# A change to a kernel

A Trainium2 kernel in raw Bass. Each change is traced through the code before it is run; then its result is given, and at the end why.

## The inputs

From the reference program:

~~~python
D_MODEL = 1024
BATCH = 1
SEQ = 256
DEPTH = 2
GRID_W = 64
CTX_LEN = 256
N_MIXERS = 2
N_HEADS = 16
N_KV_HEADS = 4
HEAD_DIM = D_MODEL // N_HEADS
GROUP = N_HEADS // N_KV_HEADS
Q_DIM = N_HEADS * HEAD_DIM
KV_DIM = N_KV_HEADS * HEAD_DIM
WINDOW = 128
BLOCK = 128
ROPE_THETA = 10000.0
ROPE_QUARTER = HEAD_DIM // 4
CONV_WIDTH = 3
D_FF = 2816
N_MOD = 9
RMS_EPS = 1e-6
NEG_INF = -1e30
HALF_STEP = 0.5
DEPTH_2 = 1
HEAD_DIM_2 = 64
ROPE_DIM = HEAD_DIM_2 // 4
ROPE_THETA_2 = 500000.0
NORM_EPS = 1e-6
ATTN_SCALE = HEAD_DIM_2 ** -0.5
NSA_HEADS = 8
NSA_GROUPS = 2
NSA_REP = NSA_HEADS // NSA_GROUPS
CMP_LEN = 32
CMP_STRIDE = 16
CMP_HIDDEN = 256
SEL_BLOCK = 64
SEL_TOPN = 8
WINDOW_2 = 512
WIN_QBLOCK = 128
NSA_QCHUNK = 64
MOBA_HEADS = 8
MOBA_BLOCK = 256
MOBA_TOPK = 3
MOBA_QCHUNK = 16
PAD_MULT = 256
D_FF_2 = ((-(-8 * D_MODEL // 3)) + 255) // 256 * 256
PLE_DIM = 256
IN_COLS = sum(IN_SPLITS)
IN_CUTS = tuple(int(c) for c in np.cumsum(IN_SPLITS)[:-1])
def setup_inputs(seed=0):
    out = dict(first_inputs(seed))
    for name, value in second_inputs(seed + 1).items():
        if name != "x":
            out[name + "_2"] = value
    return out
def setup_inputs(seed=0):
    import zlib
    import numpy as np
    out = dict(_drawn_inputs(seed))
    spreads = {}
    factors = {'attn_sink': 8.0,
     'nsa_q_gain_2': 7.18,
     'nsa_kc_gain_2': 8.0,
     'nsa_ks_gain_2': 8.0,
     'nsa_kw_gain_2': 8.0,
     'nsa_pe_k_2': 8.0,
     'nsa_pe_v_2': 3.951,
     'moba_q_gain_2': 7.178,
     'moba_k_gain_2': 8.0,
     'g_ple_2': 3.98}
    for name, (base, spread) in spreads.items():
        noise = np.random.default_rng([zlib.crc32(name.encode()), seed]).standard_normal(out[name].shape)
        drawn = base * np.exp(spread * noise) if base else spread * noise
        out[name] = __import__('jax').numpy.asarray(drawn.astype(out[name].dtype))
    for name, factor in factors.items():
        out[name] = (out[name] * factor).astype(out[name].dtype)
    return out
~~~

## The kernel

This version passes the check below. Parts that the changes do not touch are left out, as marked.

~~~python
from collections import namedtuple
from contextlib import ExitStack
import concourse.bass as bass
from concourse import mybir
F32 = mybir.dt.float32
F32R = mybir.dt.float32r
I32 = mybir.dt.int32
ALU = mybir.AluOpType
ACT = mybir.ActivationFunctionType
P = 128
D = 1024
NC = D // P
S = 256
T2 = 2 * S
D_FF = 2816
FFN_HALVES = (10, 12)
HID = max(FFN_HALVES)
assert sum(FFN_HALVES) * P == D_FF
N_MOD = 9
# ... lines 20 to 26 left out
PI_SAFE = 3.1415925
PARTS = ((0, 0), (0, 1), (1, 0))
N_FIRST = 2 * NC
N_MODS = 2 * N_MOD * NC
NT = 14
# ... lines 32 to 38 stand in the diff
    def phase(name, ul, elems, src=None, at=0, cols=COLS[X]):
        first[name] = len(units)
        for n in ul:
            units.append(Unit(name, n, src or name, at + n, elems, cols))
    def ffn(f, gu, dn):
        n0, n1 = FFN_HALVES
        if f < 3:
            k = APART[f]
            phase(f"gu{f}ax", range(k), UNIT, gu)
            phase(f"gu{f}az", range(k), UNIT, gu, cols=COLS[Z])
            phase(f"gu{f}a", range(k, n0), UNIT, gu, cols=BOTH)
            phase(f"dn{f}a", range(NC), n0 * P, dn + "a", cols=BOTH)
            phase(f"gu{f}b", range(n1), UNIT, gu, n0, BOTH)
            phase(f"dn{f}bx", range(NC), n1 * P, dn + "b")
            phase(f"dn{f}bz", range(NC), n1 * P, dn + "b", cols=COLS[Z])
        else:
            phase(f"gu{f}a", range(n0), UNIT, gu)
            phase(f"dn{f}a", range(NC), n0 * P, dn + "a")
            phase(f"gu{f}b", range(n1), UNIT, gu, n0)
            phase(f"dn{f}b", range(NC), n1 * P, dn + "b")
# ... lines 59 to 66 left out
    phase("attn_kvx", range(2), UNIT, "attn_kv")
    phase("attn_q", range(NC // 2), UNIT)
    phase("attn_kvz", range(2), UNIT, "attn_kv", cols=COLS[Z])
    phase("attn_o", range(NC // 2), UNIT)
    ffn(3, "gu11", "dn11")
    phase("w_in_a", range(8), UNIT)
    phase("w_in_b", range(2), UNIT)
    phase("w_in_c", range(2), UNIT)
    phase("w_in_d", range(8), UNIT)
    phase("w_up", range(4), UNIT)
    phase("w_out", range(4), UNIT)
    ffn(4, "gu2", "dn2")
    phase("ple_gate", range(4), UNIT)
    phase("ple_proj", range(1), UNIT)
    return units, first
UNITS, FIRST = weight_units()
COUNT = {name: sum(u.phase == name for u in UNITS) for name in FIRST}
def phase_units(*names):
    return [u for name in names for u in range(FIRST[name], FIRST[name] + COUNT[name])]
def numbered(units, start=0):
# ... lines 87 to 93 stand in the diff
assert made == N_MODS
def mods_by(u):
    return sum(len(g) for v, g in MOD_OF.items() if v < u)
GU = [f"gu{f}{h}" for f in range(5) for h in "ab"] + [f"gu{f}a{s}" for f in range(3) for s in "xz"]
GATED = numbered(sorted(phase_units("conv_cux", "conv_cuz", *GU)))
HALVED = numbered(sorted(phase_units("conv_b", *GU)))
CONV = numbered(phase_units("conv_cux", "conv_cuz"))
def halves_by(tile, *names):
    return max(HALVED[u] + 1 for u in phase_units(*[n for n in names if n in FIRST]) if UNITS[u].ul == tile)
def sum_out(o):
    return 2 * o + 1
def sum_in(i):
    return 2 * i if i < 7 else i + 6
def build(nc, t, out, vec_at):
    pe, dve, act, sp, pool = nc.tensor, nc.vector, nc.scalar, nc.sync, nc.gpsimd
# ... lines 109 to 111 left out
    def sem(name):
        return nc.alloc_semaphore(name)
# ... lines 114 to 126 left out
    tok = sb("tok", [P, 9])
    stats = sb("stats", [P, 5, 64])
    y = sb("y", [P, NC, T2])
    mod_raw = [sb(f"mod_raw{j}", [P, D]) for j in range(2)]
    mod_sb = sb("mod_sb", [P, N_MODS, 2])
    cond = sb("cond", [P, NC, 2])
    ab = sb("ab", [P, 2, NC, 2])
    ps_g = mem.enter_context(nc.psum_tensor("ps_g", [P, 4, 512], F32))
    ps_s = mem.enter_context(nc.psum_tensor("ps_s", [P, 4, 512], F32))
# ... lines 136 to 139 left out
    h1 = [sb(f"h{j}", [P, NC, T2], F32R, b1) for j in range(2)]
    wide = sb("wide", [P, 2, 2, S + 2], F32, b1)
    cond_b = sb("cond_b", [P, 2, D], F32, b1)
    early1 = ExitStack()
    w_scale = [y[:].rearrange("p a (b n) -> p (a b) n", n=P).rearrange("p (m k) n -> p m k n", m=4),
               sb("w_scale", [P, 4, NC, P], F32, early1)[:]]
    w_shift = sb("w_shift", [P, NC, D], F32, early1)
# ... lines 147 to 153 left out
    hid1 = [sb(f"hid{j}", [P, HID, T2], F32R, b1) for j in range(2)]
# ... lines 155 to 177 left out
    b_mod = vecs[:, vec_at["b_mod"]:vec_at["b_mod"] + 2 * N_MODS].rearrange("p (m s) -> p m s", s=2)
    dump = ps_s[:, 2:4, :].rearrange("p a n -> p (a n)")
# ... lines 180 to 198 left out
    def mod_at(layer, k):
        a = (layer * N_MOD + k) * NC
        return mod_sb[:, a:a + NC, :]
    def g_at(layer, n):
        a = vec_at["norm_g"] + (layer * 6 + n) * 2 * NC
        return vecs[:, a:a + 2 * NC].rearrange("p (c s) -> p c s", s=2)
    def compress_w(kv, jp):
        if kv == 1:
            return yt[:, jp, :]
        if jp < 8:
            return x[:, jp, S:T2]
        return mod_raw[(jp - 8) // 4][:, S * (jp % 4):S * (jp % 4) + S]
    IN = [(0, 0, 0), (0, 3, 2), (0, 6, 4), (1, 0, 0), (1, 3, 2), (1, 6, 4)]
    IN2 = {6: "g_mix", 7: "g_ffn", 8: "g_ple"}
    OUT = [(0, 2, 1, 0.5), (0, 5, 3, 1.0), (0, 8, 5, 0.5), (1, 2, 1, 0.5), (1, 5, 3, 1.0), (1, 8, 5, 0.5)]
    def stream_of(u):
        return Z if UNITS[u].cols == COLS[Z] else X
    def slot(p, s):
        return pair_slots[p % 2][:, :, COLS[s]]
# ... lines 218 to 224 stand in the diff
        "outz": ("v01", "23", "Vab", "cd", ""),
        "kvq": ("v", "01", "23", "V", "ab", "cd", ""),
    }
    Item = namedtuple("Item", "q k n mask sink neg_sink weight v tile half qt first last open close")
    items1, items2 = [], []
    for tile in range(NC):
        for half in range(2):
            head = (tile // 4) * 8 + half * 4 + tile % 4
            kvh = head // 4
            for qt in range(2):
                rws = slice(half * HD, (half + 1) * HD)
                items1.append(Item(
                    q1[rws, tile, qt * P:(qt + 1) * P], k1[rws, kvh // 2, :], T2, band[:, qt, :],
# ... lines 238 to 240 left out
    for tile in range(4):
        for half in range(2):
            head = half * 4 + tile
            rws = slice(half * HD, (half + 1) * HD)
            for qt in range(2):
# ... lines 246 to 251 left out
                for b, (kt_, vc_) in enumerate(((12, 0), (13, P))):
# ... lines 253 to 255 left out
    for j in range(4):
        for half in range(2):
            rws = slice(half * HD, (half + 1) * HD)
# ... lines 259 to 267 left out
        for it in items:
            closed.append(n)
            n += it.close
        return Attention(items, hid, b, kept, closed)
    att1 = attention_plan(items1, hid1, 0, 0)
# ... lines 273 to 279 stand in the diff
    cond_in = sem("cond_in")
    scale_in = [sem(f"scale_in{j}") for j in range(2)]
    shift_in = [sem(f"shift_in{j}") for j in range(NC)]
    raw_in = [sem(f"raw_in{j}") for j in range(2)]
    mod_in = [sem(f"mod_in{j}") for j in range(2)]
    hi_made, lo_made = sem("hi_made"), sem("lo_made")
# ... lines 286 to 292 stand in the diff
        [sem(f"{n}_{s}") for s in "xz"]
        for n in ("sq_made", "sq_added", "sums_done", "var_made", "std_made", "rstd_made", "spread"))
    ab_made = sem("ab_made")
    n_mult, n_shift, n_high, n_low, o_scaled, o_mult, o_added = (
        [sem(f"{n}_{s}") for s in "xz"]
        for n in ("n_mult", "n_shift", "n_high", "n_low", "o_scaled", "o_mult", "o_added"))
    conv_mid = sem("conv_mid")
    conv_step = sem("conv_step")
    pads_made = sem("pads_made")
    rot_turned, rot_made, rot_step = sem("rot_turned"), sem("rot_made"), sem("rot_step")
    neg_made = sem("neg_made")
    i_scores, i_top, i_max, i_exp, i_total, i_sum, i_normed, i_turned, i_copied, i_out, i_half, i_kept, i_sink = (
        sem(n) for n in ("i_scores", "i_top", "i_max", "i_exp", "i_total", "i_sum", "i_normed", "i_turned", "i_copied",
                         "i_out", "i_half", "i_kept", "i_sink"))
    gn_hi, gn_lo = sem("gn_hi"), sem("gn_lo")
    flat_made = sem("flat_made")
    angle_step, sines_made = sem("angle_step"), sem("sines_made")
    br_logits, br_sig, br_turned, br_copied, br_made = (
        sem(n) for n in ("br_logits", "br_sig", "br_turned", "br_copied", "br_made"))
    r_square, r_summed, r_var, r_std, r_rows, r_spread, r_normed = (
        sem(n) for n in ("r_square", "r_summed", "r_var", "r_std", "r_rows", "r_spread", "r_normed"))
    r_swapped, r_cos, r_sin, r_rotated = (sem(n) for n in ("r_swapped", "r_cos", "r_sin", "r_rotated"))
    c_first, c_hidden, c_turned, c_hid_c, c_second = (
        sem(n) for n in ("c_first", "c_hidden", "c_turned", "c_hid_c", "c_second"))
    kc_copied, vc_copied, kc_squared, kc_summed, kc_var, kc_std, kc_step, kc_swapped, kc_made = (
        sem(n) for n in ("kc_copied", "vc_copied", "kc_squared", "kc_summed", "kc_var", "kc_std", "kc_step",
                         "kc_swapped", "kc_made"))
    merge_a, merge_sum, merge_hi, merge_lo = (sem(n) for n in ("merge_a", "merge_sum", "merge_hi", "merge_lo"))
    p_hi, p_lo = sem("p_hi"), sem("p_lo")
    pair_done, pair_mult, pair_added = sem("pair_done"), sem("pair_mult"), sem("pair_added")
    def sync_program():
        for dst, src in ((vecs[:], t["vecs"]), (mats[:], t["mats"]), (swap2[:], t["swap2"])):
            sp.dma_start(dst, src).then_inc(consts_in, 16)
        sp.dma_start(cond_b[:], t["cond"].partition_broadcast(P)).then_inc(cond_in, 16)
# ... lines 327 to 342 stand in the diff
                sp.dma_start(mod_raw[g % 2][:], t["w_mod"][g]).then_inc(mod_in[g % 2], 16)
        for pair in range(NC // 2):
            two = slice(2 * pair, 2 * pair + 2)
            sp.wait_ge(pair_added, pair + 1)
            sp.dma_start(out[:, two, :], x[:, two, 0:S]).then_inc(stored, 16)
# ... lines 348 to 354 stand in the diff
                for k in range(NC):
                    mm = pe.matmul(ps_g[0:2, n, :], cond[:, k, :], w_scale[n][:, :, k, :],
                                   start=(k == 0), stop=(k == NC - 1))
                mm.then_inc(by_pe, 1)
                pe.wait_ge(copied_by_pe, n + 1)
                for m in range(4):
# ... lines 361 to 367 stand in the diff
                    mm = pe.matmul(ps_s[:, s, S + j:S + j + 1], pair_of(ssum, s)[:, a, j * P:(j + 1) * P],
                                   ones[:, 0:1], start=(a == 0), stop=(a == 1))
            mm.then_inc(sums_done[s], 1)
        def spread_out(r, s):
            pe.wait_ge(rstd_made[s], r + 1)
            for j in range(2):
                mm = pe.matmul(ps_s[:, s, j * P:(j + 1) * P],
                               tok[:, 4 * s + 2 + j:4 * s + 3 + j].to_broadcast([P, P]), ident, start=True, stop=True)
            mm.then_inc(spread[s], 1)
        def rstd(r, s):
            sums(r, s)
            spread_out(r, s)
        def normed(i, s):
            return lambda k: pe.wait_ge(n_low[s], 4 * i + k // 2 + 1)
        def feature_unit(u, acts, kc, mt, ready=None, beside=None):
            w = [w_[u % 2][:, 0:kc * mt * P].rearrange("p (k n) -> p k n", k=kc) for w_ in (w_hi, w_lo)]
            cs = UNITS[u].cols
# ... lines 385 to 399 left out
        def token_unit(u, acts, beside=None):
# ... lines 401 to 403 left out
            for i in range(UNITS[u].cols.start // P, UNITS[u].cols.stop // P):
                for k in range(NC):
                    if beside is not None:
                        beside(i * NC + k)
                    for n, (wp, ap) in enumerate(PARTS):
                        mm = pe.matmul(ps_g[:, 2 * (u % 2) + i // 2, S * (i % 2):S * (i % 2) + S],
                                       acts[ap][:, k, i * P:(i + 1) * P], w[wp][:, k, :],
                                       start=(k == 0 and n == 0), stop=(k == NC - 1 and n == 2))
                    if k == NC // 2 - 1 and (i + 1) * P == UNITS[u].cols.stop:
                        mm.then_inc(half_done, 1)
            mm.then_inc(unit_done, 1)
        def feature_phase(name, acts, kc, mt, ready=None, beside=None):
            for n, u in enumerate(phase_units(name)):
                feature_unit(u, acts, kc, mt, ready if n == 0 else None,
                             None if beside is None else lambda at, n=n: beside(n, at))
        def norms_at(s, o, sums_o, spread_o, i, sums_i, spread_i):
            def beside(n, at):
                if (n, at) == sums_o:
                    sums(sum_out(o), s)
                if (n, at) == spread_o:
                    spread_out(sum_out(o), s)
                if (n, at) == sums_i:
                    sums(sum_in(i), s)
                if (n, at) == spread_i:
                    spread_out(sum_in(i), s)
            return beside
# ... lines 430 to 436 stand in the diff
                              norms_at(Z, i - 1, (0, 12), (1, 0), i, (4, 6), (4, 14)))
                feature_phase(f"gu{f}az", h, NC, 2, normed(i, Z))
            feature_phase(f"gu{f}a", h, NC, 2, normed(i, X) if f >= 3 else None)
            feature_phase(f"dn{f}a", hid, n0, 1, lambda k: pe.wait_ge(
                half_lo, halves_by(k, f"gu{f}a", f"gu{f}ax", f"gu{f}az")))
            feature_phase(f"gu{f}b", h, NC, 2)
            by_tile = lambda k: pe.wait_ge(half_lo, halves_by(k, f"gu{f}b"))
            if f < 3:
                o = (0, 2, 3)[f]
                feature_phase(f"dn{f}bx", hid, n1, 1, by_tile)
                feature_phase(f"dn{f}bz", hid, n1, 1, None,
                              norms_at(X, o, (1, 1), (1, 9), o + 1, (4, 11), (5, 3)))
            else:
                feature_phase(f"dn{f}b", hid, n1, 1, by_tile)
        def conv():
            feature_phase("conv_cux", h1, NC, 2, normed(1, X), norms_at(Z, 0, (0, 12), (1, 0), 1, (4, 10), (5, 1)))
            feature_phase("conv_cuz", h1, NC, 2, normed(1, Z))
            feature_phase("conv_b", h1, NC, 2)
            b = HALVED[FIRST["conv_b"]]
            feature_phase("conv_outx", hid1, NC, 2, lambda k: pe.wait_ge(half_lo, b + k // 2 + 1))
            feature_phase("conv_outz", hid1, NC, 2, None,
# ... lines 458 to 464 left out
        def attention(a):
            N = len(a.items)
            def scores(i):
# ... lines 468 to 470 left out
                pe.matmul(ps_g[:, i % 3, 0:it.n], it.q, it.k, start=True, stop=True).then_inc(i_scores, 1)
# ... lines 472 to 481 left out
            def outputs(i):
# ... lines 483 to 485 left out
                if it.open and a.closed[i] >= 2:
                    pe.wait_ge(i_kept, a.kept + a.closed[i] - 1)
# ... lines 488 to 500 left out
            pe.wait_ge(i_kept, a.kept + a.items[-1].tile + 1)
# ... lines 502 to 625 left out
        def up_phase():
            for u in phase_units("w_up"):
                w = [w_[u % 2][:].rearrange("p (k n) -> p k n", k=NC) for w_ in (w_hi, w_lo)]
                for src in range(2):
# ... lines 630 to 632 left out
                    for m in range(2):
                        for k in range(4):
                            for n, (wp, ap) in enumerate(PARTS):
                                mm = pe.matmul(ps_g[:, 2 * (u % 2) + m, src * S:(src + 1) * S],
# ... lines 637 to 639 left out
        def ple():
            feature_phase("ple_gate", h2, NC, 2, normed(8, X))
            u = FIRST["ple_proj"]
# ... lines 643 to 645 left out
            pe.wait_ge(lo_made, 2 * u + 2)
            for pair in range(NC // 2):
                for m in (2 * pair, 2 * pair + 1):
                    for k in range(2):
                        for n, (wp, ap) in enumerate(PARTS):
# ... lines 651 to 661 stand in the diff
        ffn(2, 3, h1, hid1)
        attn_layer()
        rstd(sum_out(4), X)
        rstd(sum_in(5), X)
        ffn(3, 5, h1, hid1)
        rstd(sum_out(5), X)
        rstd(sum_in(6), X)
# ... lines 669 to 672 left out
        attention(att2)
        up_phase()
        feature_phase("w_out", h2, NC, 2, lambda k: pe.wait_ge(merge_lo, k // 2 + 1))
        rstd(sum_in(7), X)
        ffn(4, 7, h2, hid2)
# ... lines 678 to 703 stand in the diff
                cols = slice(n * half, (n + 1) * half)
                dve.wait_ge(hi_made, 2 * u + n + 1)
                dve.tensor_tensor(w_lo[u % 2][:, cols], w_raw[u % 2][:, cols], w_hi[u % 2][:, cols].bitcast(F32),
                                  ALU.subtract).then_inc(lo_made, 1)
        def low_split(u):
            low_half(u, 0)
            low_half(u, 1)
        def low_ahead(u):
            low_half(u + 3, 0)
        def low_put_off(u):
            low_half(u + 2, 1)
            low_ahead(u)
# ... lines 716 to 722 stand in the diff
            dve.tensor_scalar(var, ps_s[:, s, S:S + 2], 1.0 / D, EPS, ALU.mult, ALU.add).then_inc(var_made[s], 1)
            dve.wait_ge(std_made[s], r + 1)
            dve.reciprocal(rstd, var).then_inc(rstd_made[s], 1)
        def spread_of(s):
            return ps_s[:, s:s + 1, 0:S].to_broadcast([P, 2, S])
        def mods_there(layer, k):
            needed = 2 * ((layer * N_MOD + k + 1) * NC - N_FIRST)
            if needed > 0:
                dve.wait_ge(mod_step, needed)
        def root_out(o, s):
            if s == X:
                layer, k, n, weight = OUT[o]
                mods_there(layer, k)
# ... lines 736 to 743 stand in the diff
                                         ALU.add, ALU.mult).then_inc(ab_made, 1)
            root(sum_in(i), s)
        def out_pairs(o, s, pairs):
            for p in pairs:
                dve.wait_ge(o_scaled[s], 4 * o + p + 1)
                if p == 0:
                    dve.wait_ge(spread[s], sum_out(o) + 1)
                dve.tensor_tensor(slot(p, s), slot(p, s), spread_of(s), ALU.mult).then_inc(o_mult[s], 1)
# ... lines 752 to 755 left out
        def in_mult(i, s, p):
            if p == 0:
                dve.wait_ge(spread[s], sum_in(i) + 1)
            if p >= 2:
                dve.wait_ge(n_low[s], 4 * i + p - 1)
            if i < 6:
                dve.tensor_tensor(slot(p, s), x[:, 2 * p:2 * p + 2, COLS[s]], spread_of(s),
                                  ALU.mult).then_inc(n_mult[s], 1)
# ... lines 764 to 779 left out
        def beside(code, o, i, s, h):
            if "v" in code:
                root_out(o, s)
            out_pairs(o, s, [int(c) for c in code if c.isdigit()])
            if "V" in code:
                root_in(i, s)
            for p in range(4):
                if "abcd"[p] in code:
                    in_pair(i, s, h, p)
# ... lines 789 to 793 left out
        def turn_of(u, hid=None, keep_off=False):
# ... lines 795 to 798 left out
            if ph[:2] == "gu":
# ... lines 800 to 802 left out
                dve.tensor_tensor(prod[:, j, cs], gate_tmp[:, j, cs], ps_g[:, 2 * j + 1, cs],
                                  ALU.mult).then_inc(evac, 1)
            elif ph[:7] == "conv_cu":
# ... lines 806 to 808 left out
                dve.tensor_tensor(wide[:, j, s, 1:S + 1], gate_tmp[:, j, cs], ps_g[:, 2 * j + 1, cs],
                                  ALU.mult).then_inc(evac, 1)
            elif ph == "conv_b":
                dve.wait_ge(unit_done, u + 1)
                dve.wait_ge(half_lo, HALVED[u])
                dve.tensor_tensor(prod[:], y[:, 2 * ul:2 * ul + 2, :], ps_g[:, 2 * j:2 * j + 2, :],
                                  ALU.mult).then_inc(evac, 1)
            elif ph == "dn4a" or ph[:2] == "dn" and ph[3] == "b":
                d = x[:, ul, cs] if ph[2] == "4" else y[:, ul, cs]
                dve.wait_ge(unit_done, u + 1)
                if ph == "dn4b":
                    dve.wait_ge(evac, FIRST["dn4a"] + ul + 1)
                dve.tensor_tensor(d, d, ps_g[:, 2 * j, cs], ALU.add).then_inc(evac, 1)
            elif ph == "w_out":
                d = x[:, 2 * ul:2 * ul + 2, 0:S]
                dve.wait_ge(unit_done, u + 1)
                dve.tensor_tensor(d, d, ps_g[:, 2 * j:2 * j + 2, 0:S], ALU.add).then_inc(evac, 1)
# ... lines 826 to 831 left out
            elif ph[:7] == "conv_cu":
                for n, tap in enumerate((0, 2)):
# ... lines 834 to 837 left out
                    dve.scalar_tensor_tensor(y[:, ul, cs], wide[:, j, s, tap:tap + S], vec("conv_w", tap * NC + ul),
                                             y[:, ul, cs], ALU.mult, ALU.add).then_inc(conv_step, 1)
# ... lines 840 to 850 left out
        def window(us, codes, o, i, s, hid=None):
            beside(codes[0], o, i, s, h1)
            for u, code in zip(us, codes[1:], strict=True):
                turn_of(u, hid)
                beside(code, o, i, s, h1)
                low_ahead(u)
        def rotate1(rr, src, dst):
# ... lines 858 to 862 left out
            dve.tensor_tensor(dst, src, cos, ALU.mult).then_inc(rot_step, 1)
            dve.tensor_tensor(m1, ps_s[:, 2, :].rearrange("p (a n) -> p a n", a=2), sin,
                              ALU.mult).then_inc(rot_step, 1)
            dve.wait_ge(rot_step, 2 * rr + 2)
            dve.tensor_tensor(dst, dst, m1, ALU.add).then_inc(rot_made, 1)
        def attention(a):
# ... lines 869 to 904 left out
            def keep_low(i):
                it = a.items[i]
                if it.close:
                    n = a.closed[i]
                    dve.wait_ge(i_half, a.kept + n + 1)
                    dve.tensor_tensor(a.hid[1][:, it.tile, 0:S], ps_s[:, n % 2, 0:S],
                                      a.hid[0][:, it.tile, 0:S].bitcast(F32), ALU.subtract).then_inc(i_kept, 1)
# ... lines 912 to 922 left out
        def attn_layer():
# ... lines 924 to 942 left out
            dve.tensor_copy(k1[:, :, S:T2], k_raw[:, :, S:T2]).then_inc(rot_made, 1)
            dve.tensor_scalar(vec("neg_sink", 0, 16), vec("sink", 0, 16), -1.0, None, ALU.mult).then_inc(neg_made, 1)
# ... lines 945 to 978 left out
        def normalise_rows(pairs):
            for n, pair in enumerate(pairs):
                dve.wait_ge(r_spread, pair + 1)
                for j in (2 * pair, 2 * pair + 1):
                    dve.scalar_tensor_tensor(qk[:, j, :], qk[:, j, :], vec("qk_gain", j),
                                             ps_s[:, BANKS[n], S * (j % 2):S * (j % 2) + S],
                                             ALU.mult, ALU.mult).then_inc(r_normed, 1)
        def rotate2(pairs, n0):
            for n, pair in enumerate(pairs):
# ... lines 988 to 990 left out
                dve.tensor_tensor(ring[pair % 4].rearrange("p (a n) -> p a n", a=2),
                                  ps_s[:, BANKS[n0 + n], :].rearrange("p (a n) -> p a n", a=2),
                                  rope2[:, 1:2, :].to_broadcast([P, 2, S]), ALU.mult).then_inc(r_sin, 1)
# ... lines 994 to 999 left out
        def projections():
            turns(phase_units("w_in_a", "w_in_b"))
            dve.wait_ge(loads2_in, 16 * 11)
            dve.wait_ge(evac, FIRST["w_in_c"])
# ... lines 1004 to 1021 left out
            dve.tensor_scalar(comp[:, 0, :, 0], comp[:, 0, :, 0], vec("any_block"), None,
                              ALU.mult).then_inc(br_made, 1)
            dve.wait_ge(r_summed, 2)
            dve.tensor_scalar(rows[:], ps_s[0:2 * NT, 0, 0:S], 1.0 / HD, EPS, ALU.mult, ALU.add).then_inc(r_var, 1)
# ... lines 1026 to 1045 left out
            dve.tensor_scalar(kc_tmp, ps_s[:, 1, KC], 1.0 / HD, EPS, ALU.mult, ALU.add).then_inc(kc_var, 1)
# ... lines 1047 to 1049 left out
            dve.scalar_tensor_tensor(kc, kc, vec("kc_gain"), kc_tmp, ALU.mult, ALU.mult).then_inc(kc_step, 1)
# ... lines 1051 to 1055 left out
            dve.tensor_tensor(kc_tmp, ps_s[:, 1, KC], rope2[:, 1, ends], ALU.mult).then_inc(kc_step, 1)
            dve.tensor_tensor(kc, kc, rope2[:, 0, ends], ALU.mult).then_inc(kc_step, 1)
            dve.wait_ge(kc_step, 4)
            dve.tensor_tensor(kc, kc, kc_tmp, ALU.add).then_inc(kc_made, 1)
        def up_phase():
            for u in phase_units("w_up"):
# ... lines 1062 to 1066 left out
                dve.tensor_tensor(pa, gates[:, 2 * ul:2 * ul + 2, :], ps_g[:, 2 * j:2 * j + 2, 0:S],
                                  ALU.mult).then_inc(merge_a, 1)
                dve.tensor_tensor(pb, gates[:, 2 * ul + NC:2 * ul + NC + 2, :], ps_g[:, 2 * j:2 * j + 2, S:T2],
                                  ALU.mult).then_inc(evac, 1)
# ... lines 1071 to 1079 left out
                low_ahead(u)
        def ple():
# ... lines 1082 to 1085 left out
            dve.wait_ge(evac, FIRST["ple_proj"])
            for pair in range(NC // 2):
                two = slice(2 * pair, 2 * pair + 2)
                dve.wait_ge(pair_done, pair + 1)
                dve.tensor_tensor(yt[:, two, :], gates[:, two, :], ps_g[:, pair, :].rearrange("p (b n) -> p b n", b=2),
                                  ALU.mult).then_inc(pair_mult, 1)
                dve.wait_ge(pair_mult, pair + 1)
                dve.tensor_tensor(x[:, two, 0:S], x[:, two, 0:S], yt[:, two, :], ALU.add).then_inc(pair_added, 1)
        def last_of(name):
            return phase_units(name)[-1]
# ... lines 1096 to 1112 stand in the diff
        window(phase_units("conv_cux"), BESIDE["cux"], 0, 1, Z)
        turns(phase_units("conv_cuz"))
        dve.wait_ge(conv_step, 2 * len(CONV))
        turns(phase_units("conv_b"), hid1)
        turns(phase_units("conv_outx"))
        window(phase_units("conv_outz"), BESIDE["outz"], 1, 2, X)
        window(phase_units("gu1ax"), BESIDE["gux"], 1, 2, Z, hid1)
        ffn_units(1, hid1)
        window(phase_units("dn1bz"), BESIDE["dnz"], 2, 3, X)
        window(phase_units("gu2ax"), BESIDE["gux"], 2, 3, Z, hid1)
        ffn_units(2, hid1)
        window(phase_units("dn2bz"), BESIDE["dnz"], 3, 4, X)
        attn_layer()
        between(4, 5, h1)
        low_put_off(last_of("attn_o"))
        ffn_units(3, hid1, last_off=True)
# ... lines 1129 to 1135 left out
        dve.wait_ge(evac, FIRST["gu4a"])
# ... lines 1137 to 1139 left out
        dve.wait_ge(evac, FIRST["ple_gate"])
# ... lines 1141 to 1143 left out
    def scalar_program():
# ... lines 1145 to 1153 left out
        def grows(u):
            return UNITS[u].elems > UNITS[u - 2].elems
        def high_split(u):
            high_half(u, 0)
            high_half(u, 1)
# ... lines 1159 to 1163 left out
        def squares(r, s, p, src):
            if p == 0 and r:
                act.wait_ge(sums_done[s], r)
            if p >= 2:
                act.wait_ge(sq_added[s], 3 * r + p - 1)
            act.activation(pair_of(ssum if p == 0 else sq, s), src[:, 2 * p:2 * p + 2, COLS[s]],
                           ACT.Square).then_inc(sq_made[s], 1)
        def first_mods():
            act.wait_ge(consts_in, 48)
            act.activation(cond[:], vec("cond", 0, 2 * NC).rearrange("p (k s) -> p k s", s=2),
# ... lines 1174 to 1190 stand in the diff
            act.activation(var, var, ACT.Sqrt).then_inc(std_made[s], 1)
        def sqrt_ready():
            act.activation(tok[:, 8:9], tok[:, 8:9], ACT.Sqrt)
        def scaled(o, s, p):
            if p >= 2:
                act.wait_ge(o_added[s], 4 * o + p - 1)
            for a in range(2):
                ins = act.activation(slot(p, s)[:, a, :], y[:, 2 * p + a, COLS[s]], ACT.Copy,
                                     scale=ab[:, 1, 2 * p + a, s:s + 1])
            ins.then_inc(o_scaled[s], 1)
        def root_out(o, s):
            act.wait_ge(ab_made, 2 * o + 2)
            scaled(o, s, 0)
            scaled(o, s, 1)
            root(sum_out(o), s)
        def given_back(o, s, p):
            act.wait_ge(o_added[s], 4 * o + p + 1)
            squares(sum_out(o) + 1, s, p, x)
            if p < 2:
# ... lines 1210 to 1215 stand in the diff
                for a in range(2):
                    c = 2 * p + a
                    ins = act.activation(slot(p, s)[:, a, :], slot(p, s)[:, a, :], ACT.Identity,
                                         bias=mod_at(layer, k)[:, c, s:s + 1], scale=ab[:, 0, c, s:s + 1])
                ins.then_inc(n_shift[s], 1)
                act.wait_ge(n_shift[s], 4 * i + p + 1)
            act.activation(h[0][:, 2 * p:2 * p + 2, COLS[s]], slot(p, s), ACT.Copy).then_inc(n_high[s], 1)
        def beside(code, o, i, s, h):
            if "v" in code:
                root_out(o, s)
            for c in code:
                if c.isdigit():
                    given_back(o, s, int(c))
            if "V" in code:
                root(sum_in(i), s)
            for p in range(4):
                if "abcd"[p] in code:
                    taken_in(i, s, h, p)
        def between(o, i, h):
            sqrt_ready()
# ... lines 1236 to 1239 left out
        def turn_of(u, hid=None, keep_off=False):
# ... lines 1241 to 1250 left out
            elif ph[:2] == "dn" and ph[3] == "a" and ph != "dn4a":
                act.wait_ge(unit_done, u + 1)
                act.activation(y[:, ul, cs], ps_g[:, 2 * j, cs], ACT.Copy).then_inc(evac, 1)
# ... lines 1254 to 1257 left out
            elif ph[:7] == "attn_kv":
                act.wait_ge(unit_done, u + 1)
                if ul == 0:
                    act.activation(k_raw[:, :, cs], ps_g[:, 2 * j:2 * j + 2, cs], ACT.Copy).then_inc(evac, 1)
# ... lines 1262 to 1304 left out
        def window(us, codes, o, i, s, hid=None):
            if "v" in codes[0]:
                sqrt_ready()
            beside(codes[0], o, i, s, h1)
            for u, code in zip(us, codes[1:], strict=True):
                turn_of(u, hid)
                if grows(u + 3):
                    beside(code, o, i, s, h1)
                    high_ahead(u)
                else:
                    high_ahead(u)
                    beside(code, o, i, s, h1)
        def attention(a):
# ... lines 1318 to 1341 left out
            for s in range(N + 6):
                if s < N:
                    exponent(s)
                if 0 <= s - 3 < N:
                    copy_turned(s - 3)
# ... lines 1347 to 1353 stand in the diff
            kz, vz = phase_units("attn_kvz")
            turn_of(kz)
            high_ahead(kz)
            turn_of(vz)
            attention(att1)
            high_ahead(vz)
            act.wait_ge(i_kept, NC)
            turns(phase_units("attn_o"), last_off=True)
        def second_loads():
            loads = [
                (x[:, :, S:T2], t["cw1"][0].rearrange("p (k n) -> p k n", k=8)),
                (mod_raw[0][:], t["cw1"][1][:, 0:1024]),
                (mod_raw[1][:], t["cw1"][1][:, 1024:2048]),
# ... lines 1367 to 1383 left out
        def projections():
            turns(phase_units("w_in_a", "w_in_b"))
            act.wait_ge(loads2_in, 16 * 11)
            act.wait_ge(evac, FIRST["w_in_c"])
# ... lines 1388 to 1423 left out
            turn_of(d[6])
# ... lines 1425 to 1432 left out
            turn_of(d[7])
        def up_phase():
            for u in phase_units("w_up"):
                ul = UNITS[u].ul
# ... lines 1437 to 1439 left out
                high_ahead(u)
        def last_of(name):
            return phase_units(name)[-1]
        def ffn_units(f, hid, last_off=False):
# ... lines 1444 to 1452 stand in the diff
        window(phase_units("dn0bz"), BESIDE["dnz"], 0, 1, X)
        window(phase_units("conv_cux"), BESIDE["cux"], 0, 1, Z)
        turns(phase_units("conv_cuz"))
        turns(phase_units("conv_b"), hid1)
        turns(phase_units("conv_outx"))
        window(phase_units("conv_outz"), BESIDE["outz"], 1, 2, X)
        window(phase_units("gu1ax"), BESIDE["gux"], 1, 2, Z, hid1)
        ffn_units(1, hid1)
        window(phase_units("dn1bz"), BESIDE["dnz"], 2, 3, X)
        window(phase_units("gu2ax"), BESIDE["gux"], 2, 3, Z, hid1)
        ffn_units(2, hid1)
        window(phase_units("dn2bz"), BESIDE["dnz"], 3, 4, X)
        attn_layer()
        between(4, 5, h1)
        high_put_off(last_of("attn_o"))
        ffn_units(3, hid1, last_off=True)
        sqrt_ready()
        beside("v0123", 5, 6, X, h2)
        second_loads()
        sqrt_ready()
# ... lines 1473 to 1486 left out
    def pool_program():
# ... lines 1488 to 1497 left out
        def window(codes, o, s, per_pair):
            for n, code in enumerate(codes):
                if per_pair and n and n % per_pair == 0:
                    add(sum_out(o), Z, n // per_pair - 1)
                for c in code:
                    if c.isdigit():
                        add(sum_out(o) + 1, s, int(c))
        def cosines(pairs):
            for pair in pairs:
                two = qk[:, 2 * pair:2 * pair + 2, :]
                pool.wait_ge(r_swapped, pair + 1)
                pool.tensor_tensor(two, two, rope2[:, 0:1, :].to_broadcast([P, 2, S]), ALU.mult).then_inc(r_cos, 1)
# ... lines 1510 to 1544 left out
def layout(i):
# ... lines 1546 to 1589 left out
    tok = np.arange(S)
# ... lines 1591 to 1659 left out
~~~

## The check

Each version is built for the chip and then run in the instruction-level simulator with its race detector on. The run must end, and the outputs must be finite and agree with the reference within bounds. A version can fail by a data race, a semaphore race, a deadlock, NaN or inf, wrong values, a read of memory that it has not written, or a refusal by the build. The simulator fills memory that was never written with NaN and refuses most reads of bytes that still belong to an earlier tile.

## Change 1, to the kernel above

~~~diff
--- before.py
+++ after.py
@@ -32,7 +32,7 @@
 X, Z = 0, 1
 COLS = (slice(0, S), slice(S, T2))
 BOTH = slice(0, T2)
-APART = (4, 7, 7)
+APART = (6, 7, 7)
 Unit = namedtuple("Unit", "phase ul src at elems cols")
 def weight_units():
     units, first = [], {}
@@ -87,7 +87,7 @@
     return {u: start + n for n, u in enumerate(units)}
 MOD_OF, made = {}, N_FIRST
 for name, n in (("gu0a", 2), ("dn0a", 1), ("gu0b", 2), ("conv_b", 2), ("gu1a", 2), ("dn1a", 1), ("gu1b", 2),
-                ("gu2a", 2), ("dn2a", 1), ("gu2b", 2)):
+                ("gu2a", 2), ("dn2a", 1), ("gu2b", 2), ("gu3b", 1)):
     for u in phase_units(name):
         MOD_OF[u] = range(made, min(made + n, N_MODS))
         made = MOD_OF[u].stop
@@ -218,7 +218,7 @@
     def pair_of(a, s):
         return a[:, s, :].rearrange("p (a n) -> p a n", a=2)
     BESIDE = {
-        "first": ("", "a", "bc", "d", ""),
+        "first": ("", "", "V", "", "ab", "cd", ""),
         "dnz": ("", "v", "01", "23", "V", "a", "b", "cd", ""),
         "gux": ("v", "0", "12", "3", "V", "ab", "cd", ""),
         "cux": ("v", "0", "1", "23", "V", "ab", "cd", "", ""),
@@ -273,7 +273,7 @@
     att2 = attention_plan(items2, hid2, len(items1), NC)
     turned = [ps_g[:, 3, :], ps_s[:, 2, :], ps_s[:, 3, :]]
     consts_in = sem("consts_in")
-    x_in = sem("x_in")
+    x_in, ctx_in = sem("x_in"), sem("ctx_in")
     band_in, rope1_in = sem("band_in"), sem("rope1_in")
     loads2_in = sem("loads2_in")
     stored = sem("stored")
@@ -286,7 +286,7 @@
     half_done, unit_done, evac = sem("half_done"), sem("unit_done"), sem("evac")
     gate_made, half_hi, half_lo = sem("gate_made"), sem("half_hi"), sem("half_lo")
     cond_made = sem("cond_made")
-    mod_step, first_mod = sem("mod_step"), sem("first_mod")
+    mod_step, first_mod = sem("mod_step"), [sem(f"first_mod_{s}") for s in "xz"]
     by_pe, copied_by_pe, first_turned = sem("by_pe"), sem("copied_by_pe"), sem("first_turned")
     first_kept = sem("first_kept")
     sq_made, sq_added, sums_done, var_made, std_made, rstd_made, spread = (
@@ -327,16 +327,22 @@
         def shifts(a, b):
             for g in range(a, b):
                 sp.dma_start(w_shift[:, g, :], t["w_mod"][g]).then_inc(shift_in[g], 16)
-        sp.dma_start(w_scale[0], t["w_scale"][0]).then_inc(scale_in[0], 16)
-        sp.dma_start(x[:, :, 0:S], t["x"]).then_inc(x_in, 16)
-        shifts(0, 4)
-        sp.dma_start(x[:, :, S:T2], t["ctx"]).then_inc(x_in, 16)
-        sp.dma_start(w_scale[1], t["w_scale"][1]).then_inc(scale_in[1], 16)
-        shifts(4, NC)
-        for u, unit in enumerate(UNITS):
+        def weights(u):
+            unit = UNITS[u]
             if u >= 2:
                 sp.wait_ge(lo_made, 2 * (u - 2) + 2)
             sp.dma_start(w_raw[u % 2][:, 0:unit.elems], t[unit.src][unit.at]).then_inc(raw_in[u % 2], 16)
+        sp.dma_start(x[:, :, 0:S], t["x"]).then_inc(x_in, 16)
+        sp.dma_start(w_scale[0], t["w_scale"][0]).then_inc(scale_in[0], 16)
+        shifts(0, 4)
+        sp.dma_start(w_scale[1], t["w_scale"][1]).then_inc(scale_in[1], 16)
+        weights(0)
+        shifts(4, NC)
+        sp.dma_start(x[:, :, S:T2], t["ctx"]).then_inc(ctx_in, 16)
+        for u in range(1, len(UNITS)):
+            weights(u)
+            if u - 3 in MOD_OF and UNITS[u - 3].phase == "gu3b":
+                sp.wait_ge(i_kept, NC)
             for g in MOD_OF.get(u - 3, ()):
                 if g >= N_FIRST + 2:
                     sp.wait_ge(mod_step, 2 * (g - N_FIRST - 1))
@@ -348,7 +354,6 @@
         sp.wait_ge(stored, 16 * (NC // 2))
     def tensor_program():
         def first_mods():
-            pe.wait_ge(consts_in, 48)
             pe.wait_ge(cond_made, 1)
             for n in range(2):
                 pe.wait_ge(scale_in[n], 16)
@@ -361,7 +366,11 @@
                     mm = pe.transpose(ps_g[:, 2 + n, 2 * m:2 * m + 2], ring[n][0:2, m * P:(m + 1) * P],
                                       ident[0:2, 0:2])
                 mm.then_inc(first_turned, 1)
+                if n == 0:
+                    spread_out(sum_in(0), X)
         def sums(r, s):
+            if r == 0:
+                pe.wait_ge(consts_in, 48)
             pe.wait_ge(sq_added[s], 3 * (r + 1))
             for j in range(2):
                 for a in range(2):
@@ -430,7 +439,8 @@
         def ffn(f, i, h, hid):
             n0, n1 = FFN_HALVES
             if f == 0:
-                feature_phase("gu0ax", h, NC, 2, normed(i, X))
+                feature_phase("gu0ax", h, NC, 2, normed(i, X),
+                              norms_at(Z, -1, None, None, 0, (2, 6), (3, 6)))
                 feature_phase("gu0az", h, NC, 2, normed(i, Z))
             elif f < 3:
                 feature_phase(f"gu{f}ax", h, NC, 2, normed(i, X),
@@ -651,11 +661,8 @@
                             mm = pe.matmul(ps_g[:, pair, S * (m % 2):S * (m % 2) + S], w[wp][:, k, m * P:(m + 1) * P],
                                            hid2[ap][:, k, :], start=(k == 0 and n == 0), stop=(k == 1 and n == 2))
                 mm.then_inc(pair_done, 1)
+        sums(sum_in(0), X)
         first_mods()
-        sums(sum_in(0), X)
-        sums(sum_in(0), Z)
-        spread_out(sum_in(0), X)
-        spread_out(sum_in(0), Z)
         ffn(0, 0, h1, hid1)
         conv()
         ffn(1, 2, h1, hid1)
@@ -678,26 +685,33 @@
         rstd(sum_in(8), X)
         ple()
     def vector_program():
-        def products(w, g, done, before):
-            for s in range(2):
-                if s == 0 and before:
-                    dve.wait_ge(done, before - 1)
-                dve.tensor_tensor_reduce(dump if s == 0 else w, w, cond_b[:, s, :], 1.0, b_mod[:, g, s:s + 1],
-                                         ALU.mult, ALU.add, mod_sb[:, g, s:s + 1]).then_inc(done, 1)
+        def product(w, g, s, into):
+            return dve.tensor_tensor_reduce(into, w, cond_b[:, s, :], 1.0, b_mod[:, g, s:s + 1],
+                                            ALU.mult, ALU.add, mod_sb[:, g, s:s + 1])
+        def first_products(tiles, s):
+            for g in tiles:
+                if s == X:
+                    dve.wait_ge(shift_in[g], 16)
+                    if g:
+                        dve.wait_ge(first_mod[X], g)
+                product(w_shift[:, g, :], g, s, dump if s == X else w_shift[:, g, :]).then_inc(first_mod[s], 1)
+        def first_scales(n):
+            tiles = slice(NC + 4 * n, NC + 4 * n + 4)
+            dve.wait_ge(first_turned, n + 1)
+            dve.tensor_tensor(mod_sb[:, tiles, :], ps_g[:, 2 + n, 0:8].rearrange("p (m s) -> p m s", s=2),
+                              b_mod[:, tiles, :], ALU.add).then_inc(first_kept, 1)
         def first_mods():
-            dve.memset(tok[:], 1.0).then_inc(first_kept, 1)
+            dve.memset(tok[:, 8:9], 1.0).then_inc(first_kept, 1)
             dve.wait_ge(consts_in, 48)
+            root(sum_in(0), X)
             dve.wait_ge(cond_made, 2)
-            for n in range(2):
-                for g in range(4 * n, 4 * n + 4):
-                    dve.wait_ge(shift_in[g], 16)
-                    products(w_shift[:, g, :], g, first_mod, 2 * g)
-                tiles = slice(NC + 4 * n, NC + 4 * n + 4)
-                dve.wait_ge(first_turned, n + 1)
-                dve.tensor_tensor(mod_sb[:, tiles, :], ps_g[:, 2 + n, 0:8].rearrange("p (m s) -> p m s", s=2),
-                                  b_mod[:, tiles, :], ALU.add).then_inc(first_kept, 1)
+            first_products(range(4), X)
+            first_scales(0)
+            low_split(0)
+            first_products(range(4, NC), X)
+            first_scales(1)
             dve.wait_ge(first_kept, 3)
-            dve.wait_ge(first_mod, 2 * NC)
+            first_scale_of_norm()
         def low_half(u, n):
             if u < len(UNITS):
                 half = UNITS[u].elems // 2
@@ -716,7 +730,11 @@
         def mod_products(g):
             n = g - N_FIRST
             dve.wait_ge(mod_in[g % 2], 16 * (n // 2 + 1))
-            products(mod_raw[g % 2][:], g, mod_step, 2 * n)
+            w = mod_raw[g % 2][:]
+            if n:
+                dve.wait_ge(mod_step, 2 * n - 1)
+            product(w, g, X, dump).then_inc(mod_step, 1)
+            product(w, g, Z, w).then_inc(mod_step, 1)
         def root(r, s):
             var, rstd = tok[:, 4 * s:4 * s + 2], tok[:, 4 * s + 2:4 * s + 4]
             dve.wait_ge(sums_done[s], r + 1)
@@ -736,8 +754,12 @@
                 dve.scalar_tensor_tensor(ab[:, 1], mod_at(layer, k), weight, g_at(layer, n),
                                          ALU.mult, ALU.mult).then_inc(ab_made, 1)
             root(sum_out(o), s)
+        def first_scale_of_norm():
+            layer, k, n = IN[0]
+            dve.scalar_tensor_tensor(ab[:, 0], mod_at(layer, k + 1), 1.0, g_at(layer, n),
+                                     ALU.add, ALU.mult).then_inc(ab_made, 1)
         def root_in(i, s):
-            if s == X and i < 6:
+            if s == X and 0 < i < 6:
                 layer, k, n = IN[i]
                 mods_there(layer, k + 1)
                 dve.scalar_tensor_tensor(ab[:, 0], mod_at(layer, k + 1), 1.0, g_at(layer, n),
@@ -1096,17 +1118,23 @@
         def ffn_units(f, hid, last_off=False):
             turns(phase_units(*[n for n in (f"gu{f}az", f"gu{f}a", f"dn{f}a", f"gu{f}b", f"dn{f}bx", f"dn{f}b")
                                 if n in FIRST]), hid, last_off)
-        first_mods()
         dve.memset(wide[:, :, :, 0:1], 0.0).then_inc(pads_made, 1)
         dve.memset(wide[:, :, :, S + 1:S + 2], 0.0).then_inc(pads_made, 1)
-        dve.wait_ge(x_in, 32)
-        root_in(0, X)
-        root_in(0, Z)
-        low_split(0)
+        dve.wait_ge(x_in, 16)
+        first_mods()
         beside("abcd", None, 0, X, h1)
         low_split(1)
         low_half(2, 0)
-        window(phase_units("gu0ax"), BESIDE["first"], None, 0, Z, hid1)
+        dve.wait_ge(ctx_in, 16)
+        first_products((2, 3), Z)
+        dve.wait_ge(first_mod[Z], 2)
+        for n, u in enumerate(phase_units("gu0ax")):
+            turn_of(u, hid1)
+            beside(BESIDE["first"][n + 1], None, 0, Z, h1)
+            if n < 3:
+                first_products(((4, 5), (6, 7), (0, 1))[n], Z)
+                dve.wait_ge(first_mod[Z], 2 * n + 4)
+            low_ahead(u)
         ffn_units(0, hid1)
         window(phase_units("dn0bz"), BESIDE["dnz"], 0, 1, X)
         dve.wait_ge(pads_made, 2)
@@ -1174,17 +1202,17 @@
                            ACT.Silu).then_inc(cond_made, 1)
             act.wait_ge(cond_in, 16)
             act.activation(cond_b[:], cond_b[:], ACT.Silu).then_inc(cond_made, 1)
+            act.wait_ge(x_in, 16)
+            for p in range(4):
+                squares(sum_in(0), X, p, x)
+            act.wait_ge(first_kept, 1)
+            sqrt_ready()
+            root(sum_in(0), X)
             for n in range(2):
                 act.wait_ge(by_pe, n + 1)
                 act.activation(ring[n][0:2, :], ps_g[0:2, n, :], ACT.Copy).then_inc(copied_by_pe, 1)
                 if n == 0:
-                    act.wait_ge(x_in, 32)
-                    for s in (X, Z):
-                        for p in range(4):
-                            squares(sum_in(0), s, p, x)
-            high_split(0)
-            high_split(1)
-            act.wait_ge(first_kept, 1)
+                    high_split(0)
         def root(r, s):
             var = tok[:, 4 * s:4 * s + 2]
             act.wait_ge(var_made[s], r + 1)
@@ -1210,6 +1238,8 @@
                 scaled(o, s, p + 2)
         def taken_in(i, s, h, p):
             act.wait_ge(n_mult[s], 4 * i + p + 1)
+            if i == 0:
+                act.wait_ge(first_mod[s], NC)
             if i < 6:
                 layer, k, n = IN[i]
                 act.wait_ge(ab_made, 2 * i + 1)
@@ -1347,7 +1377,7 @@
                 if 0 <= s - 6 < N:
                     keep_high(s - 6)
         def attn_layer():
-            act.wait_ge(mod_step, 2 * (N_MODS - N_FIRST))
+            act.wait_ge(mod_step, 2 * mods_by(FIRST["attn_kvx"]))
             act.dma_start(band, t["band"]).then_inc(band_in, 16)
             act.dma_start(rope1, t["rope1"]).then_inc(rope1_in, 16)
             window(phase_units("attn_kvx", "attn_q"), BESIDE["kvq"], 3, 4, Z)
@@ -1444,9 +1474,11 @@
             turns(phase_units(*[n for n in (f"gu{f}az", f"gu{f}a", f"dn{f}a", f"gu{f}b", f"dn{f}bx", f"dn{f}b")
                                 if n in FIRST]), hid, last_off)
         first_mods()
-        root(sum_in(0), X)
-        root(sum_in(0), Z)
         beside("abcd", None, 0, X, h1)
+        high_split(1)
+        act.wait_ge(ctx_in, 16)
+        for p in range(4):
+            squares(sum_in(0), Z, p, x)
         high_half(2, 0)
         window(phase_units("gu0ax"), BESIDE["first"], None, 0, Z, hid1)
         ffn_units(0, hid1)
~~~

### Trace

1. Hunks in order.
 - `APART` 4→6 for f = 0: unit counts of `gu0ax`, `gu0az`, `gu0a`.
 - `MOD_OF` gains `("gu3b", 1)`.
 - `BESIDE["first"]` has 7 codes.
 - `x_in` splits into `x_in` and `ctx_in`; `first_mod` becomes one semaphore per stream.
 - SP: loads reordered, `weights(u)` extracted, `i_kept` wait before late `mod_raw` loads.
 - PE: `sums(…X)` first, consts wait moved, X spread inside `first_mods`, Z sums and spread inside `gu0ax`.
 - DVE: products split into X and Z, `tok` memset narrowed, `first_scale_of_norm`, new loop over `gu0ax`.
 - ACT: new order of squares, root and splits; `first_mod[s]` wait in `taken_in`; `attn_layer` wait lowered.

2. Modulation count. `N_MODS` = 144 and `N_FIRST` = 16, so 128 tiles are due. Before: gu0a 6·2 = 12, dn0a 8, gu0b 24, gu1 and gu2 each 6+8+24 = 38, which is 120, and the passing assert makes conv_b 8. Now gu0a gives 4·2 = 8, leaving 124, and gu3b supplies 4 from its first four units. The `min(made + n, N_MODS)` makes the other eight ranges empty. The assert holds.

3. Does any `mods_there` on DVE now wait for products that come later on DVE? Running totals: after gu0a 8, dn0a 16, gu0b 40, conv_b 48, gu1a 54, dn1a 62, gu1b 86, gu2a 92, dn2a 100, gu2b 124, gu3b 128. Needs in tiles: OUT0 8 and IN1 24 against 40; OUT1 32 and IN2 (7+1)·8−16 = 48 against 48; OUT2 56 and IN3 72 against 86; OUT3 80 and IN4 96 against 124; OUT4 104 and IN5 120 against 124; OUT5 128 after gu3b. IN2 is met exactly, because `window(… "outz")` follows conv_b. No wait is short.

4. The late `mod_raw` loads. ACT now waits only for `2 * mods_by(FIRST["attn_kvx"])` = 248 before loading `band` and `rope1`. Their storage is left out. If they lie in `mod_raw`, the refill for gu3b must follow attention: `sp.wait_ge(i_kept, NC)` asks for that, 8 being the close of the last item of `att1`. SP reaches this wait after issuing `weights(FIRST["gu3b"] + 3)`, long after attention, so it cannot block attention. The ring order is kept by `mod_step >= 2 * (g - N_FIRST - 1)`. `cond_b` must also survive until gu3b; it is allocated in `b1` with `h1` and `hid1`, which are in use there. Whether an overlay of attention covers it is not printed.

5. Next overwrite of `mod_raw`: `second_loads` on ACT, after `beside("v0123", 5, …)`. That waits for `ab_made` 12, which DVE makes after `mods_there(1, 8)` has seen 256. The last products have therefore finished. `dump` (`ps_s` banks 2 and 3) during gu3b follows attention's `turned` use, since DVE's last `keep_low` depends on the outputs made from the copies. Closed.

6. Startup for deadlock. ACT: cond, `cond_b`, `x_in` 16, four X squares, `first_kept` 1 (memset, DVE's first act in `first_mods`), `root` X. PE: `sums(0, X)` needs `sq_added[X]` 3 from Pool, whose body is left out and untouched. DVE: `root` X makes var, ACT the Sqrt, DVE the reciprocal. PE issues `by_pe` 1 and waits for the copy, which ACT makes after its root. PE turns n = 0, then `spread_out` X on `rstd_made[X]` 1. ACT does `high_split(0)`; its `raw_in` load is issued by SP without a wait. DVE: products 0–3, `first_scales(0)`, `low_split(0)`, products 4–7, `first_scales(1)` on `first_turned` 2, for which PE needs ACT's second copy after `high_split(0)`. No cycle. `first_kept` reaches 3.

7. Constants and `tok`. PE's removed `consts_in` wait covered `ident`; the wait at r = 0 in `sums` now precedes every PE use. Columns 0–7 of `tok` lose the memset. Are they read unwritten? `root` writes var (4s..4s+1) and rstd (4s+2..4s+3) before Sqrt or `spread_out` reads them; column 8 is still set before `sqrt_ready`. Closed by `var_made` and `rstd_made`.

8. `first_mod` and `dump`. X product g waits for `first_mod[X] >= g`, so two `dump` writes are ordered. The Trainium skill warns that DVE program order alone does not make a dependency safe. `mod_products` with n = 0 has no `mod_step` wait: ACT waits for `first_mod[X]` 8 in `taken_in`, and the later `n_high` chain reaches DVE long before gu0a. `mod_sb` read as bias is thus guarded, for Z by `first_mod[Z]` 8. `ab[:, 0]` is made once, `ab_made` = 1, matching `2 * i + 1`; `0 < i` prevents a second one.

9. The delayed Z products read and overwrite `w_shift`, which belongs to `early1`; `hid1` may be placed over it. If `hid1` starts where `w_scale[1]` (16 KiB) did, its 2 × 24 KiB equals 16 + 32 KiB. High tiles 0–7 cover `w_scale[1]`, 8–11 cover shift 0 and 1; low tiles 2j and 2j+1 cover shift j+2. Order: (2,3) before unit 0, then (4,5), (6,7), (0,1) after units 0, 1, 2, with waits of 2, 4, 6, 8. Low tiles 0–3 are free before unit 0, low 4–7 after unit 0, low 8–11 after unit 1, and high 8 and 9 are needed only in `gu0a`, after all. ACT's write there follows DVE's `evac` from after the wait. The order fits exactly; the allocation lines between are left out.

10. The Z norm inside `gu0ax`. Six units take codes 1–6: "", "V", "", "ab", "cd", "". DVE after unit 1 waits for `sums_done[Z]` 1; PE makes it in unit 2 at step 6. Unit 2's splits: half 0 before the loop, and half 1 with unit 0's turn by the scheme of `low_put_off` (the `turn_of` lines are partly out). PE's spread in unit 3 waits for `rstd_made[Z]`, made by DVE after unit 1. Unit 3 needs `low_ahead(0)` plus the half in turn 1, both earlier than "V". DVE's "ab" after unit 3 finds spread Z done. On ACT, `grows` is false for equal sizes, so `high_ahead` comes before the root. `norms_at` with None never evaluates `sum_out(-1)`. No cycle.

11. `ctx` half of x: ACT squares Z after `ctx_in` 16, DVE `in_mult` Z after its own `ctx_in` wait. PSUM: transposes in `ps_g` banks 2 and 3 are read by DVE before `n_low[X]`, which PE awaits in unit 0, so unit 1 writes later. X spread is bank 0 of `ps_s`, Z sums bank 1, `dump` banks 2 and 3: by the Trainium skill's PSUM page a collision needs the same bank, and these differ.

12. Weighing. No printed line yields a cycle, an unordered pair or a short count. The riskiest access is the Z product's in-place write to `w_shift` beside the first `hid1` tiles, closed by `dve.wait_ge(first_mod[Z], 2 * n + 4)` and its order of tiles. The unseen placement of `band`, `rope1` and `cond_b` leaves some risk of a race or wrong values. The forecast is a pass.

Verdict before the run: it passes the check (chance of passing: 79 in 100).

### Result

The version passed the check. It also gave the right result on a Trainium2 chip.

## Why change 1 passed

A near version deadlocked:

~~~text
DeadlockException: Deadlock detected!
simulate(): machine quiescent with 43 timeline(s) still parked — deadlock:
  core 0 I-18931: parked on SemWait { wait: SyncWait { sync_type: semaphore, id: 147, ant_name: Some("std_made_z"), wait_mode: sem_ge_imm, wait_value: Some(8), wait_reg: None }, receive_overhead_ns: 7 }
  core 0 I-23104: parked on SemWait { wait: SyncWait { sync_type: semaphore, id: 131, ant_name: Some("mod_step"), wait_mode: sem_ge_imm, wait_value: Some(256), wait_reg: None }, receive_overhead_ns: 4 }
[cut]
~~~

From that version to this one:

~~~diff
--- before.py
+++ after.py
@@ -1378,5 +1378,5 @@
                     keep_high(s - 6)
         def attn_layer():
-            act.wait_ge(mod_step, 2 * (N_MODS - N_FIRST))
+            act.wait_ge(mod_step, 2 * mods_by(FIRST["attn_kvx"]))
             act.dma_start(band, t["band"]).then_inc(band_in, 16)
             act.dma_start(rope1, t["rope1"]).then_inc(rope1_in, 16)
~~~

The place most easily broken is ACT's wait at the head of `attn_layer`. Raising `APART[0]` from 4 to 6 leaves `gu0a` four units, so it makes 8 modulation tiles instead of 12. The missing 4 go to `("gu3b", 1)`, which runs after attention. Of 128 tiles only 124 exist before `attn_kvx`; `mod_step` gains 2 per tile, so it can stand at 248 there, not 256.

The line that holds is `act.wait_ge(mod_step, 2 * mods_by(FIRST["attn_kvx"]))`, which asks for 248. The near version kept `2 * (N_MODS - N_FIRST)`, and its message shows `mod_step` parked on 256. The other printed wait, `std_made_z` at 8, is likely DVE in `root_out(3, Z)`, as `sum_out(3)` is 7 and `root` waits for r + 1. ACT makes that square root only inside the window after its wait. DVE cannot reach `gu3b`, so the last 8 increments never come.

In the kernel before the change all 128 tiles were made by `gu2b`, so the same 256 was reachable. For the late tiles, the `lo_made` wait in `weights(u)` already holds the `mod_raw` loads until attention has ended, and `sp.wait_ge(i_kept, NC)` asks for it again; that line's removal was not run. The rule comes from the code and the message: a wait may ask only for increments that do not depend on what follows it.

The trace in hindsight. Steps 2 and 3 decided it: 124 tiles before attention, 128 after `gu3b`, every DVE need met. Step 4 gave ACT's 248 but treated the lowered wait only as a question of storage; it did not say that 256 would stall ACT for ever, which is the fault the near run shows. Step 12 named the `w_shift` overwrite as riskiest; that is another real risk, closed by its waits, but not the one shown.

Steps 4 (placement of `band`, `rope1`, `cond_b`), 9 (placement of `hid1` over `w_shift`) and 10 (where `turn_of` splits) rested on left-out lines. The simulator pass found no race or wrong value from them, and the chip's result was right; the placements themselves remain unprinted.

To carry over. When a change moves some of a semaphore's increments to a later phase, recount what can be made before each wait on it, on every engine, and lower any wait for the old total that stands before that phase, if what follows the wait does not need the moved work and any storage they share is still ordered between them.
